# A change to a kernel

A Trainium2 kernel in Tile. Each change is traced through the code before it is run; then its result is given, and at the end why.

## The reference

~~~python
import math
import jax, jax.numpy as jnp
from jax import lax
import numpy as np
D_MODEL = 1024
BATCH = 1
SEQ = 2048
DEPTH = 1
HEAD_DIM = 64
CONV_WIDTH = D_MODEL // 2
CONV_GROUPS = CONV_WIDTH // HEAD_DIM
CONV_K = 3
LRU_WIDTH = D_MODEL
LRU_HEADS = LRU_WIDTH // HEAD_DIM
LRU_CONV_K = 4
LRU_C = 8.0
MIX_WIDTH = CONV_WIDTH + LRU_WIDTH
IN_COLS = 3 * CONV_WIDTH + 2 * LRU_WIDTH
D_FF = 4 * D_MODEL
EPS = 1e-6
kernel_name = "hymba_style_shortconv_rglru_block"
def rmsnorm(x, g):
    xf = x.astype(jnp.float32)
    y = xf * lax.rsqrt(jnp.mean(xf * xf, axis=-1, keepdims=True) + EPS)
    return (y * g.astype(jnp.float32)).astype(x.dtype)
def causal_dwconv(x, w):
    k_len = w.shape[0]
    s = x.shape[1]
    xp = jnp.pad(x, ((0, 0), (k_len - 1, 0), (0, 0)))
    y = w[0] * xp[:, 0:s]
    for k in range(1, k_len):
        y = y + w[k] * xp[:, k:k + s]
    return y
def block_diag_linear(x, w, b):
    bt, s, _ = x.shape
    xh = x.reshape(bt, s, LRU_HEADS, HEAD_DIM)
    y = jnp.einsum('bshi,hij->bshj', xh, w).reshape(bt, s, LRU_WIDTH)
    return y + b
def rg_lru(x, w_a, b_a, w_x, b_x, lam):
    r = jax.nn.sigmoid(block_diag_linear(x, w_a, b_a).astype(jnp.float32))
    i = jax.nn.sigmoid(block_diag_linear(x, w_x, b_x).astype(jnp.float32))
    log_a = -LRU_C * r * jax.nn.softplus(-lam.astype(jnp.float32))
    a = jnp.exp(log_a)
    mult = jnp.sqrt(-jnp.expm1(2.0 * log_a))
    bx = mult * (i * x.astype(jnp.float32))
    def combine(lhs, rhs):
        a1, b1 = lhs
        a2, b2 = rhs
        return a1 * a2, a2 * b1 + b2
    _, h = lax.associative_scan(combine, (a, bx), axis=1)
    return h.astype(x.dtype)
def setup_inputs(seed: int = 0) -> dict:
    key = jax.random.key(seed)
    ks = jax.random.split(key, 20)
    L = DEPTH
    nrm = jax.random.normal
    x = nrm(ks[0], (BATCH, SEQ, D_MODEL), jnp.float32)
    norm_mix_g = 1.0 + 0.02 * nrm(ks[1], (L, D_MODEL), jnp.float32)
    w_in = nrm(ks[2], (L, D_MODEL, IN_COLS), jnp.float32) * D_MODEL ** -0.5
    conv_w = nrm(ks[3], (L, CONV_K, CONV_WIDTH), jnp.float32) * CONV_K ** -0.5
    rnn_conv_w = nrm(ks[4], (L, LRU_CONV_K, LRU_WIDTH), jnp.float32) * LRU_CONV_K ** -0.5
    rnn_conv_b = 0.01 * nrm(ks[5], (L, LRU_WIDTH), jnp.float32)
    w_a = nrm(ks[6], (L, LRU_HEADS, HEAD_DIM, HEAD_DIM), jnp.float32) * HEAD_DIM ** -0.5
    b_a = 0.01 * nrm(ks[7], (L, LRU_WIDTH), jnp.float32)
    w_x = nrm(ks[8], (L, LRU_HEADS, HEAD_DIM, HEAD_DIM), jnp.float32) * HEAD_DIM ** -0.5
    b_x = 0.01 * nrm(ks[9], (L, LRU_WIDTH), jnp.float32)
    a_c = jax.random.uniform(ks[10], (L, LRU_WIDTH), jnp.float32, 0.9, 0.999)
    s = a_c ** (1.0 / LRU_C)
    lru_lambda = jnp.log(s) - jnp.log1p(-s)
    g_norm_conv = 1.0 + 0.02 * nrm(ks[11], (L, CONV_WIDTH), jnp.float32)
    g_norm_rnn = 1.0 + 0.02 * nrm(ks[12], (L, LRU_WIDTH), jnp.float32)
    w_out = nrm(ks[13], (L, MIX_WIDTH, D_MODEL), jnp.float32) * MIX_WIDTH ** -0.5
    norm_mlp_g = 1.0 + 0.02 * nrm(ks[14], (L, D_MODEL), jnp.float32)
    w_mlp_in = nrm(ks[15], (L, D_MODEL, D_FF), jnp.float32) * D_MODEL ** -0.5
    w_mlp_out = nrm(ks[16], (L, D_FF, D_MODEL), jnp.float32) * D_FF ** -0.5
    final_norm_g = 1.0 + 0.02 * nrm(ks[17], (D_MODEL,), jnp.float32)
    return {"x": x, "norm_mix_g": norm_mix_g, "w_in": w_in, "conv_w": conv_w,
            "rnn_conv_w": rnn_conv_w, "rnn_conv_b": rnn_conv_b,
            "w_a": w_a, "b_a": b_a, "w_x": w_x, "b_x": b_x,
            "lru_lambda": lru_lambda, "g_norm_conv": g_norm_conv,
            "g_norm_rnn": g_norm_rnn, "w_out": w_out, "norm_mlp_g": norm_mlp_g,
            "w_mlp_in": w_mlp_in, "w_mlp_out": w_mlp_out,
            "final_norm_g": final_norm_g}
def reference(x, norm_mix_g, w_in, conv_w, rnn_conv_w, rnn_conv_b, w_a, b_a,
              w_x, b_x, lru_lambda, g_norm_conv, g_norm_rnn, w_out,
              norm_mlp_g, w_mlp_in, w_mlp_out, final_norm_g):
    split_pts = [CONV_WIDTH, 2 * CONV_WIDTH, 3 * CONV_WIDTH,
                 3 * CONV_WIDTH + LRU_WIDTH]
    for l in range(DEPTH):
        h = rmsnorm(x, norm_mix_g[l])
        u = jnp.einsum('bsd,dc->bsc', h, w_in[l])
        gate_b, gate_c, v, x_r, g = jnp.split(u, split_pts, axis=-1)
        y_conv = gate_b * causal_dwconv(gate_c * v, conv_w[l])
        xr = causal_dwconv(x_r, rnn_conv_w[l]) + rnn_conv_b[l]
        y_rnn = rg_lru(xr, w_a[l], b_a[l], w_x[l], b_x[l], lru_lambda[l])
        y_rnn = y_rnn * jax.nn.gelu(g)
        y = jnp.concatenate([rmsnorm(y_conv, g_norm_conv[l]),
                             rmsnorm(y_rnn, g_norm_rnn[l])], axis=-1)
        x = x + jnp.einsum('bsc,cd->bsd', y, w_out[l])
        h = rmsnorm(x, norm_mlp_g[l])
        z = jnp.square(jax.nn.relu(jnp.einsum('bsd,df->bsf', h, w_mlp_in[l])))
        x = x + jnp.einsum('bsf,fd->bsd', z, w_mlp_out[l])
    return rmsnorm(x, final_norm_g)
_drawn_inputs = setup_inputs
def setup_inputs(seed=0):
    import zlib
    import numpy as np
    out = dict(_drawn_inputs(seed))
    spreads = {}
    factors = {'b_a': 28.086,
     'b_x': 21.869,
     'g_norm_conv': 82.129,
     'g_norm_rnn': 62.939,
     'norm_mlp_g': 13.776,
     'final_norm_g': 23.358}
    for name, (base, spread) in spreads.items():
        noise = np.random.default_rng([zlib.crc32(name.encode()), seed]).standard_normal(out[name].shape)
        drawn = base * np.exp(spread * noise) if base else spread * noise
        out[name] = __import__('jax').numpy.asarray(drawn.astype(out[name].dtype))
    for name, factor in factors.items():
        out[name] = (out[name] * factor).astype(out[name].dtype)
    return out
~~~

## The kernel

This version passes the check below. Parts that the changes do not touch are left out, as marked.

~~~python
from contextlib import ExitStack
import concourse.bass as bass
import concourse.tile as tile
from concourse import mybir
from concourse._compat import with_exitstack
from concourse.masks import make_identity
F32 = mybir.dt.float32
F32R = mybir.dt.float32r
AF = mybir.ActivationFunctionType
ALU = mybir.AluOpType
MUL, ADD, SUB, MAX = ALU.mult, ALU.add, ALU.subtract, ALU.max
P = 128
SEQ = 2048
D = 1024
KD = D // P
TB = 512
NB = SEQ // TB
NT = TB // P
NLRU = 8
NCONV = 4
COL_B, COL_C, COL_V, COL_X, COL_G = 0, 512, 1024, 1536, 2560
DFF = 4096
NS = DFF // 512
EPS = 1e-6
TSLOTS = 23
WSLOTS = 15
WARM = 6
AHEAD = 1
OUT_AHEAD = 2
# ... lines 30 to 33 left out
FETCHW = 4
LEADW = 2
ORDER = (1, 2, 6, 5, 7, 3, 4)
STEPS = {1: (0,), 2: (1,), 6: (2,), 5: (3,), 7: (4,)}
GROUPS = [("x%d" % p, COL_X + 256 * p, "g%d" % p, COL_G + 256 * p) for p in range(4)]
GROUPS += [("c%d" % p, COL_C + 256 * p, "v%d" % p, COL_V + 256 * p) for p in range(2)]
GROUPS += [("b0", COL_B, "b1", COL_B + 256)]
NG = len(GROUPS)
ROWS = [
# ... lines 43 to 67 left out
):
    nc = tc.nc
    V = nc.vector
# ... lines 71 to 73 left out
    w1 = w_mlp_in[0]
    w2 = w_mlp_out[0]
    outf = out[0]
    cp = ctx.enter_context(tc.tile_pool(name="cp", bufs=1))
    hp = ctx.enter_context(tc.tile_pool(name="hp", bufs=2))
    tp = ctx.enter_context(tc.tile_pool(name="tp", bufs=TSLOTS))
    wp = ctx.enter_context(tc.tile_pool(name="wp", bufs=WSLOTS))
    xp = ctx.enter_context(tc.tile_pool(name="xp", bufs=4))
    gp = ctx.enter_context(tc.tile_pool(name="gp", bufs=1))
    sp = ctx.enter_context(tc.tile_pool(name="sp", bufs=4))
    dp = ctx.enter_context(
        tc.tile_pool(name="dp", bufs=2, space=bass.MemoryType.DRAM)
    )
    psp = ctx.enter_context(
        tc.tile_pool(name="psp", bufs=4, space=bass.MemoryType.PSUM)
    )
    def temp(name, shape=(P, 2, TB), dt=F32):
        return tp.tile(list(shape), dt, tag="t", name=name)
    def wtile(name, shape=(P, 2, TB), dt=F32):
        return wp.tile(list(shape), dt, tag="w", name=name)
    def psum(name, shape=(P, 2, TB)):
        return psp.tile(list(shape), F32, tag="ps", name=name)
    def wide(name, extra=0):
        return xp.tile([P, 2, 2 * TB + extra], F32, tag="x", name=name)
    def duo(name, shape):
        t = xp.tile([P, 2] + list(shape[1:]), F32, tag="x", name=name)
        return [t[:, 0], t[:, 1]]
    def quad(name, shape, dt=F32):
        t = hp.tile([P, 4] + list(shape[1:]), dt, tag="h", name=name)
        return [t[:, n] for n in range(4)]
    def small(name):
        return sp.tile([P, NT], F32, tag=name, name=name)
    def load(dst, src):
        nc.sync.dma_start(dst, src)
    def spill(nm, t, queue=None):
        d = dp.tile(list(t.shape), F32, name="d_" + nm)
        (queue or nc.sync).dma_start(d, t)
        return d
    def spill_r(nm, t, queue):
        d = dp.tile(list(t.shape), F32, name="d_" + nm)
        queue.dma_start(d, t.bitcast(F32))
        return d
    def refill(nm, d, new=None):
        t = (new or temp)(nm, tuple(d.shape))
        nc.sync.dma_start(t, d)
        return t
    WSHAPE = (P, 4, 256)
    def halves(w, col):
        v = w[:, col : col + 256].rearrange("(k p) c -> p k c", p=P)
        return [v[:, 0:4, :], v[:, 4:8, :]]
    def rows_of(w, row):
        v = w[row : row + 256, :].rearrange("(j p) n -> p j n", p=P)
        return [v[:, 0:1, :], v[:, 1:2, :]]
# ... lines 127 to 140 left out
    def round_off(hi, src, lo):
        nc.scalar.copy(hi, src)
        latest[0] = V.tensor_tensor(lo, src, hi.bitcast(F32), SUB).ins
    latest = [None]
    def split_new(src, new, nm):
        shape = list(src.shape)
        hi = new(nm + "_hi", shape, F32R)
        lo = new(nm + "_lo", shape, F32R)
        round_off(hi, src, lo)
        return hi, lo
    def load_unit(u):
        if u < len(units) and u not in raws and u not in splits:
            nm, srcs, shape, _ = units[u]
            tiles = []
            for s in srcs:
                r = wtile("raw", shape)
                load(r, s)
                tiles.append(r)
            raws[u] = tiles
    def split_unit(u):
        if u >= len(units) or u in splits:
            return
        load_unit(u)
        rs = raws.pop(u)
        n = units[u][3]
        pairs = [split_new(r, wtile, "w") for r in rs]
# ... lines 167 to 172 left out
    def take(nm, ahead=AHEAD):
        u = cursor[0]
        assert units[u][0] == nm, (units[u][0], nm)
        cursor[0] += 1
        split_unit(u)
        for v in range(u + 1, u + ahead + 1):
            load_unit(v)
        if ahead:
            load_unit(u + ahead + 1)
        for v in range(u + 1, u + ahead + 1):
            split_unit(v)
        return splits.pop(u)
    def passes(s, m):
        return [(s[0], m[0]), (s[0], m[1]), (s[1], m[0])]
    def mm_cols(ps, w, h, j, ks):
        for k in ks:
            pl = passes(w, h(k))
            for i, (ws, hs) in enumerate(pl):
                nc.tensor.matmul(
                    ps[:, j, :],
                    ws[k // 4][:, k % 4, j * P : (j + 1) * P],
                    hs,
                    start=k == 0 and i == 0,
                    stop=k == KD - 1 and i == len(pl) - 1,
                )
    def col_products(nm, w, h):
        ps = psum("ps_" + nm[0])
        for ks in (range(4), range(4, KD)):
            for j in range(2):
                mm_cols(ps, w, h, j, ks)
        return ps
    def mm_rows(ps, y, w, j, t, first, final):
        pl = passes(y, w)
        for i, (ys, ws) in enumerate(pl):
            for half in range(2):
                nc.tensor.matmul(
                    ps[:, half, :],
                    ys[:, j, t * P : (t + 1) * P],
                    ws[j][:, 0, half * 512 : (half + 1) * 512],
                    start=first and i == 0,
                    stop=final and i == len(pl) - 1,
                )
    ident = cp.tile([P, P], F32, name="ident")
    make_identity(nc, ident)
    ones = cp.tile([P, P], F32, name="ones")
# ... lines 218 to 220 left out
    def x_rows(b, th, dh):
        r0 = b * TB + th * 256
        return x[r0 : r0 + 256, dh * 512 : dh * 512 + 512].rearrange(
            "(t p) d -> p t d", p=P
        )
    def load_x(b, ths=(0, 1)):
        for th in ths:
            for dh in range(2):
                xt[b, th, dh] = temp("x")
                load(xt[b, th, dh], x_rows(b, th, dh))
    def load_xt(b, qs=range(4)):
        for q in qs:
            xtt[b, q] = temp("xT")
            src = x_t[q * 256 : q * 256 + 256, b * TB : b * TB + TB]
            load(xtt[b, q], src.rearrange("(k p) s -> p k s", p=P))
    def load_xt_part(b, th):
        for q in range(2):
            r = temp("xT", (P, 4, 256))
            c0 = b * TB + th * 256
            src = x_t[q * 512 : q * 512 + 512, c0 : c0 + 256]
            xtt[b, q, th] = r
            load(r, src.rearrange("(k p) s -> p k s", p=P))
    def x_half(b, t, dh):
        return xt[b, t // 2, dh][:, t % 2, :]
    def gain(src):
        g = temp("gain", (P, D))
        load(g, src[None, :].broadcast_to([P, D]))
        return g
# ... lines 249 to 253 left out
    prm = cp.tile([P, o], F32, name="prm")
    def par(nm, i):
        return prm[:, off[nm] + i : off[nm] + i + 1]
# ... lines 257 to 263 left out
    warm = cp.tile([P, 1], F32, name="warm")
# ... lines 265 to 280 left out
    HALF = [slice(0, 512), slice(512, D)]
    def norm_tile(b, t, g):
# ... lines 283 to 293 left out
        return xs, root
    def squares(b, ts):
        s2 = [small("s2_%d" % i)[:, : len(ts)] for i in range(2)]
        for i in range(2):
            for k, t in enumerate(ts):
                xv = x_half(b, t, i)
                nc.scalar.activation(xv, xv, AF.Square, accum_out=s2[i][:, k : k + 1])
        return s2
    def norm_rows(s2, n, rs=None):
        if rs is None:
            rs = small("rs_x")[:, :n]
        V.tensor_add(s2[0], s2[0], s2[1])
        rstd_of(rs, s2[0], n)
        return rs
    def diagonal(rs, n):
        diag = temp("diag", (P, n, P))
        for k in range(n):
            V.tensor_scalar(diag[:, k, :], ident, rs[:, k : k + 1], None, MUL)
        return diag
    def spread(rs, n, diag=None):
        if diag is None:
            diag = diagonal(rs, n)
        ps = psum("bc", (P, n * P))
        nc.tensor.matmul(ps, ones, diag.rearrange("p n q -> p (n q)"), start=True, stop=True)
        return ps
    def scale_rows(r, k0, bc, n):
        for k in range(n):
            V.scalar_tensor_tensor(r[:, k, :], r[:, k, :], par("norm_mix_g", k0 + k), bc, MUL, MUL)
# ... lines 322 to 324 left out
    ):
        h0 = (
            hp.tile([P, KD, TB], F32R, tag="h", name="h_hi"),
            hp.tile([P, KD, TB], F32R, tag="h", name="h_lo"),
# ... lines 329 to 336 left out
        def first(th, q, ns=range(3)):
            for n in ns:
                a, b = ((0, 0), (0, 1), (1, 0))[n]
                for j in range(2):
                    for k in range(4):
                        nc.tensor.matmul(
                            start_x[:, j, 256 * th : 256 * th + 256],
                            w_first[a][q][:, k, j * P : (j + 1) * P],
                            h0[b][:, 4 * q + k, 256 * th : 256 * th + 256],
                            start=q == 0 and n == 0 and k == 0,
                            stop=q == 1 and n == 2 and k == 3,
                        )
# ... lines 349 to 369 left out
    l_neg = cp.tile(L8, F32, name="l_neg")
    l_abs = cp.tile(L8, F32, name="l_abs")
    l_u = cp.tile(L8, F32, name="l_u")
    l_d = cp.tile(L8, F32, name="l_d")
    l_w = cp.tile(L8, F32, name="l_w")
    l_w2 = cp.tile(L8, F32, name="l_w2")
    l_s = cp.tile(L8, F32, name="l_s")
    sp4 = cp.tile(L8, F32, name="sp4")
    sp8 = cp.tile(L8, F32, name="sp8")
# ... lines 379 to 393 left out
    halo = cp.tile([P, NLRU, 3], F32, name="halo")
    haloc = cp.tile([P, NCONV, 2], F32, name="haloc")
    state = cp.tile([P, NLRU, 1], F32, name="state")
    rs_next = cp.tile([P, 2, NT], F32, name="rs_next")
# ... lines 398 to 401 left out
        def __init__(self, b, rs):
            self.b = b
            self.rs = rs
            self.s2 = [small("s2_%d" % i) for i in range(2)]
        def part(self, n):
            th, dh = n // 2, n % 2
            r = temp("xq")
            load(r, x_rows(self.b, th, dh))
            for k in range(2):
                c = 2 * th + k
                nc.scalar.activation(
                    r[:, k], r[:, k], AF.Square, accum_out=self.s2[dh][:, c : c + 1]
                )
        def factors(self):
            norm_rows(self.s2, NT, self.rs)
        def spread(self, bc):
            nc.scalar.copy(bc, spread(self.rs, NT))
    class Lru:
        def __init__(self, c, new=temp):
            self.c = c
            self.j = c % 2
            self.new = new
# ... lines 424 to 472 left out
        def out(self, g, acc):
            V.tensor_mul(self.y, self.v, g[:, self.j, :])
            acc = add_sq(acc, self.y, self.v)
            return spill("y", self.y, nc.scalar), acc
    def add_sq(acc, y, q):
        nc.scalar.activation(q, y, AF.Square)
        if acc is None:
            return q
        V.tensor_add(acc, acc, q)
        return acc
    def load_gate(pr):
        raw = gp.tile([P, 2, 2, P], F32, name="gate_raw")
        nc.gpsimd.dma_start(raw, gate_w[:, 2 * pr : 2 * pr + 2])
        t = temp("gate", (P, 2, 2, 2, P), F32R)
        s = (t[:, 0], t[:, 1])
        round_off(s[0], raw, s[1])
        return s
    def new_xin(pr):
        xin = wide("xr_in", 3)
        nc.scalar.copy(xin[:, :, 0:3], halo[:, 2 * pr : 2 * pr + 2, :])
        return xin
    def keep_halo(pr, xin):
        nc.gpsimd.tensor_copy(halo[:, 2 * pr : 2 * pr + 2, :], xin[:, :, 2 * TB : 2 * TB + 3])
    def block(t, blk, at=0):
        return t[:, :, at + blk * TB : at + blk * TB + TB]
    def new_cv(pr):
        cv = wide("cv", 2)
        nc.scalar.copy(cv[:, :, 0:2], haloc[:, 2 * pr : 2 * pr + 2, :])
        return cv
# ... lines 502 to 518 left out
    def conv_out(u, acc):
        for j in range(2):
            acc = add_sq(acc, u[:, j, :], temp("q", (P, 2 * TB)))
        return acc
# ... lines 523 to 537 left out
    def split_y(y, nm, c0):
        hi = temp("y_hi", dt=F32R)
        lo = temp("y_lo", dt=F32R)
        for j in range(2):
            g = par(nm, c0 + j)
            nc.scalar.activation(hi[:, j, :], y[:, j, :], AF.Copy, scale=g)
            V.scalar_tensor_tensor(
                lo[:, j, :], y[:, j, :], g, hi[:, j, :].bitcast(F32), MUL, SUB
            )
        return (hi, lo)
    def fetch_y(ys, pr, blk):
        y = temp("y")
        for j in range(2):
            load(y[:, j, :], ys[2 * pr + j][:, blk * TB : blk * TB + TB])
        return y
    def weight_sums(a11, a12, a21, a22, tt=None):
        tt = V.tensor_tensor
        tt(a11, a11, a21, SUB)
        tt(a21, a21, a22, ADD)
        tt(a22, a22, a11, SUB)
        tt(a12, a12, a22, SUB)
        return {7: a11, 5: a21, 6: a22, 3: a12}
    def keep_sums(n):
        for i, t in weight_sums(*rawkept.pop(n)).items():
            kept[n, i] = spill("wk", t)
    def mixers_plain(h):
# ... lines 564 to 567 left out
        def both(nm, drain, blks=range(2), w=None):
            w = w or take(nm)
            for blk in blks:
                drain(blk, col_products(nm, w, h[blk]))
            return w
# ... lines 573 to 576 left out
            def drain_x(blk, ps):
                nc.scalar.copy(block(xin, blk, 3), ps)
            def drain_g(blk, ps):
                nc.scalar.activation(block(g, blk), ps, AF.Gelu_apprx_tanh)
# ... lines 581 to 641 left out
    class In:
        def __init__(self, n):
            self.n = n
            self.raw = {}
            self.ready = {}
        def fetch(self, i):
            ds = kept.pop((self.n, i))
            if i in (1, 2, 4):
                self.ready[i] = [wtile("wr", WSHAPE, F32R) for _ in range(2)]
                for t, d in zip(self.ready[i], ds):
                    nc.gpsimd.dma_start(t, d)
            else:
                self.raw[i] = refill("wk", ds, wtile)
        def prepare(self, i):
            if i in self.raw:
                self.ready[i] = split_new(self.raw.pop(i), wtile, "w")
        def multiply(self, i, H):
            block_product(self, self.ready.pop(i), i, H, "in")
    def block_product(s, w, i, H, nm):
        if i in (1, 2, 5):
# ... lines 662 to 682 left out
                        skip_group_check=i not in (1, 2, 5),
                    )
    class InLru(In):
        def drain(self, i):
            add = V.tensor_add
            if i == 1:
                self.xin = new_xin(self.n)
                nc.scalar.copy(block(self.xin, 0, 3), self.x)
            elif i == 2:
                add(block(self.xin, 0, 3), self.y, block(self.xin, 0, 3))
            elif i == 6:
                nc.scalar.copy(block(self.xin, 1, 3), self.x)
            elif i == 5:
                self.g = wide("g")
                nc.scalar.copy(block(self.g, 1), self.w)
            elif i == 7:
                add(block(self.g, 1), self.x, block(self.g, 1))
            elif i == 3:
                add(block(self.xin, 1, 3), self.w, block(self.xin, 1, 3))
                self.units = [Lru(2 * self.n + k, wtile) for k in range(2)]
                self.units[0].conv(self.xin)
                self.gw = load_gate(self.n)
            elif i == 4:
                nc.scalar.activation(block(self.g, 0), self.x, AF.Gelu_apprx_tanh)
                nc.scalar.activation(block(self.g, 1), block(self.g, 1), AF.Gelu_apprx_tanh)
    class InConv(In):
        def drain(self, i):
            add = V.tensor_add
            if i == 1:
                self.c = wide("gc")
                nc.scalar.copy(block(self.c, 0), self.x)
            elif i == 2:
                add(block(self.c, 0), self.y, block(self.c, 0))
            elif i == 6:
                nc.scalar.copy(block(self.c, 1), self.x)
            elif i == 5:
                self.cv = new_cv(self.n - 4)
                nc.scalar.copy(block(self.cv, 1, 2), self.w)
            elif i == 7:
                add(block(self.cv, 1, 2), self.x, block(self.cv, 1, 2))
            elif i == 3:
                add(block(self.c, 1), self.w, block(self.c, 1))
                V.tensor_mul(block(self.cv, 1, 2), block(self.cv, 1, 2), block(self.c, 1))
            elif i == 4:
                V.tensor_mul(block(self.cv, 0, 2), self.x, block(self.c, 0))
                self.u = conv_short(self.n - 4, self.cv)
    class InGate(In):
        def drain(self, i):
            def gated(u, blk, a):
                V.tensor_mul(block(u, blk), a, block(u, blk))
            def snap(ps):
                t = temp("snap")
                nc.scalar.copy(t, ps)
                return t
            def plus(t, ps):
                V.tensor_add(t, ps, t)
                return t
            u = self.us
            if i == 1:
                self.t0 = snap(self.x)
            elif i == 2:
                gated(u[0], 0, plus(self.t0, self.y))
            elif i == 6:
                self.t1 = snap(self.x)
            elif i == 5:
                self.t2 = snap(self.w)
            elif i == 7:
                gated(u[1], 1, plus(self.t2, self.x))
            elif i == 3:
                gated(u[0], 1, plus(self.t1, self.w))
            elif i == 4:
                gated(u[1], 0, self.x)
    def mixers_blocks(H, more):
        G = [InLru(n) for n in range(4)] + [InConv(n) for n in (4, 5)] + [InGate(6)]
        seq = [(n, i) for n in range(2) for i in ORDER[:2]]
        seq += [(n, i) for n in range(2) for i in ORDER[2:]]
        seq += [(n, i) for n in range(2, NG) for i in ORDER]
        acc = None
        accA = None
        ysB = []
        for n in range(-FETCHW, len(seq)):
            for m, sums in ((n + FETCHW, True), (n + FETCHW - 1, False)):
                if 0 <= m < len(seq) and (seq[m][1] not in (1, 2, 4)) == sums:
                    G[seq[m][0]].fetch(seq[m][1])
            m = n + LEADW
            if 0 <= m < len(seq):
                G[seq[m][0]].prepare(seq[m][1])
            if n < 0:
                continue
            s, i = seq[n]
            if s == 6 and i == 1:
                G[6].us = [G[4].u, G[5].u]
            G[s].multiply(i, H)
            G[s].drain(i)
            more(n)
            if 1 <= s <= 4:
                p = G[s - 1]
                for step in ({6: (0,), 5: (1, 2), 7: (3, 4)} if s == 1 else STEPS).get(i, ()):
                    if step == 0:
                        p.units[0].gate(p.gw)
                        p.units[1].conv(p.xin)
                    elif step == 1:
                        p.units[0].scan()
                    elif step == 2:
                        p.units[1].gate(p.gw)
                        y, acc = p.units[0].out(p.g, acc)
                        ysB.append(y)
                    elif step == 3:
                        p.units[1].scan()
                    else:
                        y, acc = p.units[1].out(p.g, acc)
                        ysB.append(y)
            if s == 6 and i == 6:
                rB = stats(acc, D, "B")
                fetched = [fetch_y(ysB, pr, 0) for pr in range(2)]
            if s == 6 and i == 7:
                early = split_y(fetched[0], "g_norm_rnn", 0)
            if s == 6 and i == 3:
                accA = conv_out(G[4].u, accA)
        accA = conv_out(G[5].u, accA)
        return G[6].us, ysB, accA, rB, fetched, early
    class Up:
        def __init__(self, s):
            self.s = s
            self.ready = {}
            self.out = {}
        def load(self, fs=range(2)):
            v = w1[:, 512 * self.s : 512 * self.s + 512].rearrange(
                "(h k p) (f c) -> f h p k c", p=P, h=2, f=2
            )
            for f in fs:
                pair = duo("w1", WSHAPE)
                for h in range(2):
                    load(pair[h], v[f, h])
                if f == 0:
                    self.a11, self.a12 = pair
                else:
                    self.a21, self.a22 = pair
        def sums(self, i):
            tt = V.tensor_tensor
            if i == 6:
                self.s3 = wtile("s3", WSHAPE)
                tt(self.s3, self.a11, self.a21, SUB)
                tt(self.a21, self.a21, self.a22, ADD)
                self.s2 = self.a11
                tt(self.s2, self.a21, self.a11, SUB)
            if i == 3:
                tt(self.a12, self.a12, self.s2, SUB)
        def prepare(self, i):
            src = {1: "a11", 2: "a12", 6: "s2", 5: "a21", 7: "s3", 3: "a12", 4: "a22"}[i]
            self.ready[i] = split_new(getattr(self, src), wtile, "w")
        def multiply(self, i, H):
            block_product(self, self.ready.pop(i), i, H, "up")
        def drain(self, i, Z):
            def snap(ps):
                t = wtile("snap")
                nc.scalar.copy(t, ps)
                return t
            def square(t):
                V.scalar_tensor_tensor(t, t, 0.0, t, MAX, MUL)
            def keep(nm, t):
                Z[self.s, nm] = spill("z", t)
            tt = V.tensor_tensor
            if i == 1:
                self.c11 = snap(self.x)
            elif i == 2:
                V.tensor_add(self.c11, self.y, self.c11)
                square(self.c11)
                keep(1, self.c11)
            elif i == 6:
                self.c12 = snap(self.x)
            elif i == 5:
                self.c22 = snap(self.w)
            elif i == 7:
                V.tensor_add(self.c22, self.x, self.c22)
                square(self.c22)
                keep(4, self.c22)
            elif i == 3:
                V.tensor_add(self.c12, self.w, self.c12)
                square(self.c12)
                s3 = temp("z3")
                tt(s3, self.c11, self.c12, SUB)
                keep(7, s3)
                tt(self.c12, self.c12, self.c22, ADD)
                keep(5, self.c12)
                self.z2 = temp("z2")
                tt(self.z2, self.c12, self.c11, SUB)
                keep(6, self.z2)
            elif i == 4:
                c21 = wtile("snap")
                nc.scalar.activation(c21, self.x, AF.Relu)
                nc.scalar.activation(c21, c21, AF.Square)
                keep(2, c21)
                z4 = temp("z4")
                tt(z4, c21, self.z2, SUB)
                keep(3, z4)
    def w2_quarters(a):
        v = w2[512 * a : 512 * a + 512, :].rearrange("(f j p) (e n) -> f e p j n", p=P, f=2, e=2)
        return {11: v[0, 0], 21: v[1, 0], 12: v[0, 1], 22: v[1, 1]}
    W2 = {}
    def w2_sums(job):
        a, p = job // 2, job % 2
        v = w2[512 * a : 512 * a + 512, :].rearrange("(f j p) n -> j p f n", p=P, f=2)[p]
        ts = duo("w2", (P, D))
        tt = V.tensor_tensor
        b11, b21, b12, b22 = (t[:, e * TB : e * TB + TB] for e in range(2) for t in ts)
        for f in range(2):
            nc.gpsimd.dma_start(ts[f], v[:, f])
        tt(b22, b22, b12, SUB)
        tt(b12, b12, b11, SUB)
        tt(b11, b11, b22, ADD)
        tt(b21, b21, b11, SUB)
        for i, t in ((7, b22), (5, b12), (6, b11), (4, b21)):
            if p == 0:
                W2[a, i] = dp.tile([P, 2, TB], F32, name="d_w2")
            nc.gpsimd.dma_start(W2[a, i][:, p], t)
    class Down:
        def __init__(self, b):
            self.b = b
            self.z = {}
            self.w = {}
            self.ready = {}
        def fetch(self, i, a, Z):
            self.z[i, a] = refill("z", Z[a, i])
            if a % 2 == 0:
                self.w[i, a], self.w[i, a + 1] = duo("w2", (P, 2, TB))
            t = self.w[i, a]
            if i in (1, 2, 3):
                load(t, w2_quarters(a)[{1: 11, 2: 21, 3: 22}[i]])
            else:
                load(t, W2[a, i])
        def prepare(self, i, a):
            self.ready[i, a] = (
                split_new(self.z.pop((i, a)), wtile, "z"),
                split_new(self.w.pop((i, a)), wtile, "w"),
            )
        def multiply(self, i, a, ts=range(NT)):
            z, w = self.ready[i, a]
            if a == 0 and i in (1, 2, 5):
                ps = [psum("dn") for _ in range(2)]
                if i == 1:
                    self.x = ps
                elif i == 2:
                    self.y = ps
                else:
                    self.v = ps
            ps = {2: "y", 5: "v", 3: "v"}.get(i, "x")
            ps = getattr(self, ps)
            pl = passes(z, w)
            for t in ts:
                for p in range(2):
                    for n, (zs, ws) in enumerate(pl):
                        nc.tensor.matmul(
                            ps[t // 2][:, t % 2, :],
                            zs[:, p, t * P : (t + 1) * P],
                            ws[:, p, :],
                            start=i in (1, 2, 5) and a == 0 and p == 0 and n == 0,
                            stop=a == NS - 1 and p == 1 and n == len(pl) - 1,
                            skip_group_check=i not in (1, 2, 5),
                        )
        def drain(self, i):
            b = self.b
            def add(b, dh, ps):
                for th in range(2):
                    V.tensor_add(xt[b, th, dh], ps[th], xt[b, th, dh])
            if i == 1:
                add(b, 0, self.x)
            elif i == 2:
                add(b, 0, self.y)
            elif i == 6:
                add(b, 1, self.x)
            elif i == 5:
                add(b + 1, 1, self.v)
            elif i == 7:
                add(b + 1, 1, self.x)
            elif i == 3:
                add(b, 1, self.v)
            elif i == 4:
                add(b + 1, 0, self.x)
    def finish_squares(b, t, ss, dhs):
        for i in dhs:
            sq = temp("sq", (P, TB))
            nc.scalar.activation(sq, x_half(b, t, i), AF.Square, accum_out=ss[:, i : i + 1])
    def finish_tile(b, t, gfin, ss=None, queues=None):
        rs = small("rs")[:, 0:1]
        if ss is None:
            ss = small("ss")
            finish_squares(b, t, ss, range(2))
        else:
            finish_squares(b, t, ss, (0,))
        V.tensor_add(ss[:, 0:1], ss[:, 0:1], ss[:, 1:2])
        rstd_of(rs, ss[:, 0:1], 1)
        r0 = b * TB + t * P
        for i, sl in enumerate(HALF):
            xv = x_half(b, t, i)
            V.scalar_tensor_tensor(xv, xv, rs, gfin[:, sl], MUL, MUL)
            (queues or (nc.gpsimd, nc.gpsimd))[i].dma_start(outf[r0 : r0 + P, sl], xv)
    def finish(b):
        gfin = gain(final_norm_g)
        for t in range(NT):
            finish_tile(b, t, gfin)
    def w_out_rows(b, ysB, rB, ys, during, early):
        blk = b % 2
        po = [psum("po") for _ in range(NT)]
        for pr in range(4):
            w = take("oB%d" % pr, ahead=OUT_AHEAD)
            if pr < 2:
                ys.append(fetch_y(ysB, pr + 2, blk))
            y = early if pr == 0 else split_y(ys[pr], "g_norm_rnn", 2 * pr)
            during(pr)
            for t in range(NT):
                for j in range(2):
                    mm_rows(po[t], y, w, j, t, pr == 0 and j == 0, pr == 3 and j == 1)
        for t in range(NT):
            for dh in range(2):
                xv = x_half(b, t, dh)
                V.scalar_tensor_tensor(xv, po[t][:, dh], rB[blk][:, t : t + 1], xv, MUL, ADD)
    def turn(xs, t, r):
        ps = psum("tps", (P, KD, P))
        for k in range(KD):
            nc.tensor.transpose(ps[:, k, :], xs[:, k // 4, k % 4 * P : (k % 4 + 1) * P], ident)
        for q in range(4):
            nc.scalar.copy(r[q][:, :, t * P : (t + 1) * P], ps[:, 2 * q : 2 * q + 2, :])
    def split_conv(us, blk):
        return [split_y(block(us[pr], blk), "g_norm_conv", 2 * pr) for pr in range(2)]
    def w_out_conv(b, ys, rA, ahead, after):
        blk = b % 2
        gmlp = gain(norm_mlp_g[0])
        ws = [take("oA0", ahead=ahead), take("oA1", ahead=0)]
        xs = []
        for t in range(NT):
            po = psum("po")
            for pr in range(2):
                for j in range(2):
                    mm_rows(po, ys[pr], ws[pr], j, t, pr == 0 and j == 0, pr == 1 and j == 1)
            for dh in range(2):
                xv = x_half(b, t, dh)
                V.scalar_tensor_tensor(xv, po[:, dh], rA[blk][:, t : t + 1], xv, MUL, ADD)
            x_n, root = norm_tile(b, t, gmlp)
            xs.append(x_n)
            if t % 2:
                for dh in range(2):
                    keep_x[b, t // 2, dh] = spill("x2", xt[b, t // 2, dh], nc.gpsimd)
            if t > 1:
                with tc.issue_after(root):
                    after(t - 2, xs[t - 2])
        return xs[2:]
    class Operands:
        def __init__(self):
            self.H = {}
        def set(self, i, hi, lo):
            self.H[i] = (hi, lo)
        def first_two(self, i, src):
            if i not in self.H:
                w = hp.tile([P, 2, 4, TB], F32R, tag="h", name="H%d" % i)
                self.w = w
                self.set(i, lambda k: w[:, 0, k], lambda k: w[:, 1, k])
                self.q = 0
            q = self.q
            ks = slice(2 * q, 2 * q + 2)
            round_off(self.w[:, 0, ks], src, self.w[:, 1, ks])
            self.q += 1
        def begin(self, i):
            hl = [[temp("H%d" % i, dt=F32R) for _ in range(2)] for _ in range(2)]
            self.set(
                i,
                lambda k: hl[0][k // 2][:, k % 2, :],
                lambda k: hl[1][k // 2][:, k % 2, :],
            )
            return hl
        def put(self, hl, src, sl=slice(None)):
            for q in range(2):
                round_off(hl[0][q][:, :, sl], src[q][:, :, sl], hl[1][q][:, :, sl])
    def prepare_second():
        rows = Rows(1, small("rs_x"))
        for n in range(4):
            rows.part(n)
        load_xt(1)
        rows.factors()
        bc = temp("bcs", (P, TB))
        rows.spread(bc)
        his, los = [], []
        for q in range(4):
            r = xtt[1, q]
            scale_rows(r, 2 * q, bc, 2)
            hi, lo = split_new(r, temp, "h1")
            his.append(hi)
            los.append(lo)
        h[1] = lambda k: (his[k // 2][:, k % 2, :], los[k // 2][:, k % 2, :])
    h = [lambda k: (h0[0][:, k, :], h0[1][:, k, :]), None]
    keep_x = {}
    for b in range(0, NB, 2):
        more = b + 2 < NB
        if b == 0:
            us, ysB, accA, rB, fetched, early = mixers_plain(h)
        else:
            with tc.manual_schedule(engines={nc.tensor.engine}):
                us, ysB, accA, rB, fetched, early = mixers_blocks(ops.H, finish_operands)
        load_x(b)
        raw0 = [temp("raw0") for _ in range(4)]
        w_out_rows(b, ysB, rB, fetched, lambda pr: None, early)
        rA = stats(accA, 512, "A")
        load_x(b + 1)
        fetched = [fetch_y(ysB, pr, 1) for pr in range(2)]
        early = split_y(fetched[0], "g_norm_rnn", 0)
        xs = w_out_conv(b, split_conv(us, 0), rA, 2, lambda t, xs: turn(xs, t, raw0))
        ysA = split_conv(us, 1)
        ups = [Up(s) for s in range(NS)]
        ops = Operands()
        def during(pr):
            if pr < 2:
                turn(xs[pr], 2 + pr, raw0)
            else:
                for q in range(2):
                    ops.first_two(pr - 1, raw0[2 * pr - 4 + q])
            if pr == 3:
                ups[0].load((0,))
        w_out_rows(b + 1, ysB, rB, fetched, during, early)
        raw1 = [temp("raw1") for _ in range(4)]
        t2 = [wtile("T2") for _ in range(2)]
        his = {}
        def rest(t, xs):
            turn(xs, t, raw1)
            sl = slice(t * P, (t + 1) * P)
            for q in range(2):
                t1 = raw0[q][:, :, sl]
                V.tensor_tensor(t1, raw1[q][:, :, sl], t1, SUB)
                V.tensor_tensor(t2[q][:, :, sl], raw1[2 + q][:, :, sl], t1, SUB)
                V.tensor_tensor(raw0[2 + q][:, :, sl], raw0[2 + q][:, :, sl], t2[q][:, :, sl], SUB)
            if t == 0:
                his[6], his[5] = ops.begin(6), ops.begin(5)
            ops.put(his[6], t2, sl)
            ops.put(his[5], raw0[:2], sl)
        with tc.manual_schedule(engines={nc.tensor.engine}):
            Z = {}
            seq = [(s, i) for s in range(3) for i in ORDER[:2]]
            seq += [(s, i) for s in range(3) for i in ORDER[2:]]
            seq += [(s, i) for s in range(3, NS) for i in ORDER]
            down = Down(b)
            jobs = list(range(2 * NS))
            dseq = [(i, a) for i in ORDER for a in range(NS)]
            for n in range(-LEAD1, len(seq)):
                if n == 0:
                    xs = w_out_conv(b + 1, ysA, rA, 1, rest)
                m = n + LEAD1
                if m < len(seq):
                    s, i = seq[m]
                    ups[s].prepare(i)
                    if i in (3, 4):
                        if s == 0:
                            ups[i - 2].load((1,))
                        elif not more and s + 2 < NS:
                            ups[s + 2].load((i - 3,))
                        elif more and s == 1 and i == 3:
                            ups[3].load((0,))
                        elif more and s > 1 and s + i - 2 < NS:
                            ups[s + i - 2].load((4 - i,))
                m = n + SUMS1
                if 0 <= m < len(seq):
                    ups[seq[m][0]].sums(seq[m][1])
                if n == -LEAD1:
                    ups[1].load((0,))
                    ups[2].load((0,))
                    ups[0].load((1,))
                if n < 0:
                    continue
                s, i = seq[n]
                ups[s].multiply(i, ops.H)
                ups[s].drain(i, Z)
                if more and s > 1 and i in (1, 6, 7) and n > 12 and jobs:
                    w2_sums(jobs.pop(0))
                if n == 0:
                    rest(2, xs[0])
                if n == 1:
                    rest(3, xs[1])
                if n == 2:
                    for q in range(2):
                        V.tensor_tensor(raw1[q], raw1[2 + q], raw1[q], SUB)
                    ops.put(ops.begin(7), raw1[:2])
                if n == 3:
                    ops.put(ops.begin(3), raw1[2:])
                if n == 4:
                    ops.put(ops.begin(4), raw0[2:])
                if s == NS - 1 and i in (5, 7, 3, 4):
                    m = (5, 7, 3, 4).index(i)
                    if m < FETCH2:
                        down.fetch(*dseq[m], Z)
                    if i in (3, 4):
                        down.prepare(*dseq[i - 3])
            R = None
            for n in range(len(dseq) - (0 if more else 2)):
                m = n + LEAD2
                if 1 < m < len(dseq):
                    down.prepare(*dseq[m])
                m = n + FETCH2
                if m < len(dseq):
                    down.fetch(*dseq[m], Z)
                i, a = dseq[n]
                down.multiply(i, a)
                if a == NS - 1:
                    down.drain(i)
                if a == 2 and i in (1, 6, 5, 4):
                    bb, dh = {1: (b, 0), 6: (b, 1), 5: (b + 1, 1), 4: (b + 1, 0)}[i]
                    for th in range(2):
                        xt[bb, th, dh] = refill("x2", keep_x[bb, th, dh])
                if (i, a) == (4, 0):
                    finish(b)
                if more:
                    if (i, a) == (5, 0):
                        load_xt(2)
                        ops2 = Operands()
                    if (i, a) == (6, 1):
                        diags = [diagonal(rs_next[:, k, :], NT) for k in range(2)]
                    if (i, a) == (6, 4):
                        bcs = [temp("bcs", (P, TB)) for _ in range(2)]
                        for k in range(2):
                            nc.scalar.copy(bcs[k], spread(rs_next[:, k, :], NT, diags[k]))
                    if i == 7 and a < 4:
                        r0 = [xtt[2, q] for q in range(4)]
                        scale_rows(r0[a], 2 * a, bcs[0], 2)
                        ops2.first_two(1 + a // 2, r0[a])
                    if (i, a) == (7, 4):
                        load_xt(3)
                    if i == 3 and a < 4:
                        r1 = [xtt[3, q] for q in range(4)]
                        scale_rows(r1[a], 2 * a, bcs[1], 2)
                    if i == 3 and a in (5, 6):
                        q = a - 5
                        V.tensor_tensor(r0[q], r1[q], r0[q], SUB)
                    if i == 4 and a in (0, 1):
                        if a == 0:
                            T2 = [temp("T2") for _ in range(2)]
                        V.tensor_tensor(T2[a], r1[2 + a], r0[a], SUB)
                        V.tensor_tensor(r0[2 + a], r0[2 + a], T2[a], SUB)
                        V.tensor_tensor(r1[a], r1[2 + a], r1[a], SUB)
                    if i == 4 and a == 3:
                        ops2.put(ops2.begin(6), T2)
                    if i == 4 and a == 5:
                        ops2.put(ops2.begin(5), r0[:2])
            if not more:
                gfin = gain(final_norm_g)
                ends = [small("ss") for _ in range(NT)]
                for t in range(NT):
                    finish_squares(b + 1, t, ends[t], (1,))
                for t in range(NT):
                    for i, a in dseq[-2:]:
                        down.multiply(i, a, (t,))
                    xv = x_half(b + 1, t, 0)
                    V.tensor_add(xv, down.x[t // 2][:, t % 2], xv)
                    finish_tile(b + 1, t, gfin, ends[t], (nc.sync, nc.scalar))
        if more:
            finish(b + 1)
            ops = ops2
            def finish_operands(n):
                if n == 0:
                    ops.put(ops.begin(7), r1[:2])
                if n == 1:
                    ops.put(ops.begin(3), r1[2:])
                if n == 2:
                    ops.put(ops.begin(4), r0[2:])
_INS = ["x", "norm_mix_g", "w_in", "conv_w", "rnn_conv_w", "rnn_conv_b", "w_a", "b_a",
        "w_x", "b_x", "lru_lambda", "g_norm_conv", "g_norm_rnn", "w_out", "norm_mlp_g",
        "w_mlp_in", "w_mlp_out", "final_norm_g"]
_ARGS = ["x", "w_in", "w_out", "norm_mlp_g", "w_mlp_in", "w_mlp_out", "final_norm_g",
         "x_t", "params", "gate_w"]
_OUTS = [((1, 2048, 1024), "float32")]
def _lay_out(inputs):
    import numpy as _np
    a = {n: _np.asarray(inputs[n]) for n in _INS}
    a["x_t"] = a["x"][0].T
    a["params"] = _np.concatenate([a[n].reshape(-1, P) for n, _ in ROWS]).T
    g = _np.zeros((P, NLRU, 2, P), _np.float32)
    for n, nm in enumerate(("w_a", "w_x")):
        w = a[nm][0].reshape(NLRU, 2, 64, 64)
        for e in range(2):
            s = slice(64 * e, 64 * e + 64)
            g[s, :, n, s] = w[:, e].transpose(1, 0, 2)
    a["gate_w"] = g
    return a
def kernel(**inputs):
    import numpy as _np
    import concourse.bacc as _bacc
    import concourse.tile as _tile
    from concourse import mybir as _mybir
    from concourse.bass_utils import run_bass_kernel_spmd as _run
    nc = _bacc.Bacc("TRN2", target_bir_lowering=False, num_devices=1, dynamic_dma_scratch_size=2048)
    laid = _lay_out(inputs)
    arrays, args = {}, []
    for name in _ARGS:
        a = _np.ascontiguousarray(laid[name])
        arrays[f"in_{name}_dram"] = a
        args.append(nc.dram_tensor(f"in_{name}_dram", a.shape, _mybir.dt.from_np(a.dtype), kind="ExternalInput").ap())
    for i, (shape, dtype) in enumerate(_OUTS):
        dt = _mybir.dt.from_np(_np.dtype(dtype))
        args.append(nc.dram_tensor(f"out_{i}_dram", shape, dt, kind="ExternalOutput").ap())
    with _tile.TileContext(nc) as tc:
        block_kernel(tc, *args)
    r = _run(nc, [arrays], core_ids=[0])
    return r.results[0]["out_0_dram"]
~~~

## The check

Each version is built for the chip and then run in the instruction-level simulator with its race detector on. The run must end, and the outputs must be finite and agree with the reference within bounds. A version can fail by a data race, a semaphore race, a deadlock, NaN or inf, wrong values, a read of memory that it has not written, or a refusal by the build. The simulator fills memory that was never written with NaN and refuses most reads of bytes that still belong to an earlier tile. Tile gives a tile its slot at its first write; tiles of one tag take their slots in the order in which the code first writes them, while other ready work may be reordered; a deadlock over slots is found when the kernel is built.

## Change 1, to the kernel above

~~~diff
--- before.py
+++ after.py
@@ -880,10 +880,9 @@
         v = w2[512 * a : 512 * a + 512, :].rearrange("(f j p) (e n) -> f e p j n", p=P, f=2, e=2)
         return {11: v[0, 0], 21: v[1, 0], 12: v[0, 1], 22: v[1, 1]}
     W2 = {}
-    def w2_sums(job):
+    def w2_sums(job, ts):
         a, p = job // 2, job % 2
         v = w2[512 * a : 512 * a + 512, :].rearrange("(f j p) n -> j p f n", p=P, f=2)[p]
-        ts = duo("w2", (P, D))
         tt = V.tensor_tensor
         b11, b21, b12, b22 = (t[:, e * TB : e * TB + TB] for e in range(2) for t in ts)
         for f in range(2):
@@ -1149,8 +1148,8 @@
                 s, i = seq[n]
                 ups[s].multiply(i, ops.H)
                 ups[s].drain(i, Z)
-                if more and s > 1 and i in (1, 6, 7) and n > 12 and jobs:
-                    w2_sums(jobs.pop(0))
+                if more and s > 1 and i in (1, 5) and n > 12 and jobs:
+                    w2_sums(jobs.pop(0), duo("w2", (P, D)))
                 if n == 0:
                     rest(2, xs[0])
                 if n == 1:
@@ -1188,6 +1187,10 @@
                 if (i, a) == (4, 0):
                     finish(b)
                 if more:
+                    if n in (3, 6) and jobs:
+                        ts = quad("w2", (P, D))
+                        for k in (0, 2):
+                            w2_sums(jobs.pop(0), ts[k : k + 2])
                     if (i, a) == (5, 0):
                         load_xt(2)
                         ops2 = Operands()
~~~

### Trace

1. Hunks, in order.
 - `w2_sums(job, ts)` no longer allocates. The caller passes two [P, 1024] F32 views.
 - The Up loop calls it on `i in (1, 5)` instead of `(1, 6, 7)`, with `duo("w2", (P, D))`, pool `xp`, tag "x", 4 slots.
 - The Down loop adds, at `n in (3, 6)`, one `quad("w2", (P, D))`, pool `hp`, tag "h", 2 slots. Two jobs are popped per visit, on views 0:2 and 2:4.

2. Are the quad views legal? `quad` makes [P, 4, 1024] F32, which is 16384 bytes per partition. The existing h tiles `[P, KD, TB]` are 8·512·4 = 16384 bytes, so the slot does not grow. `t[:, n]` is [P, 1024], and `dma_start(ts[f], v[:, f])` fills all of it from a [P, 1024] source. The halves `t[:, e * TB : e * TB + TB]` are the same 512-column slices as under `duo`. The four `tt` operations are VectorE on SBUF, all starting at partition 0, so the quadrants agree. The operands are legal.

3. Does tag "h" have room during Down? For b=0 the latest h tiles are H1 and H2 from `ops.first_two`. The other operands come from `ops.begin`, which uses `temp`. The products that read H are all issued in the Up loop, before `down.multiply`. The quads at n=3 and n=6 follow in tag order. Next are `ops2.first_two(1 + a // 2, ...)` at `i == 7`, dseq index 32 onward. Each quad is released by its own sums and DMA writes, which need nothing from later h tiles. No slot cycle appears.

4. Does moving the duo to i=5 jam tag "x"? For a middle s, the w1 pairs live are pair 0 and pair 1 of s and pair 0 of s+1. `prepare(3)` ends pair 0 of s before pair 1 of s+1 is needed, and `prepare(4)` ends pair 1 of s before pair 0 of s+2. Three are held, and a w2 duo is transient in the fourth. Its release depends only on its own loads, sums and stores. This closes by that count, with fewer duos than before.

5. Are all 16 jobs still done? `jobs = list(range(2 * NS))` gives 0 to 15. In `seq`, n=0..5 are i=1,2 for s=0..2. s=0 then has n=6..10, s=1 has 11..15, and s=2 has 16..20 in order 6,5,7,3,4. s=3..7 take seven each, n=21..55.
 - s=2: i=1 was at n=4, excluded by `n > 12`. i=5 at n=17 runs job 0.
 - s=3: i=1 at n=21 and i=5 at n=24 run jobs 1 and 2.
 - s=4..7: two each, jobs 3 to 10.
 The Up loop therefore runs 11 jobs. The old condition offered 2 + 5·3 = 17 visits for 16 jobs, so it emptied the list.

6. How many does Down take? At n=3, `for k in (0, 2)` pops jobs 11 and 12. At n=6 it pops 13 and 14. No other line pops, so 11 + 4 = 15 and job 15 stays in the list. `jobs` is rebuilt at b=2, but `more` is then false, so both call sites are skipped.

7. What does job 15 own? a = 7, p = 1. Job 14 (a=7, p=0) executes `W2[a, i] = dp.tile([P, 2, TB], ...)` for i = 7, 5, 6, 4 and writes `W2[a, i][:, 0]`. The half `[:, 1]` is written only by p=1, job 15. The dictionary key exists, so tracing raises no KeyError.

8. Who reads that half? `Down.fetch` runs `load(t, W2[a, i])` over the whole [P, 2, TB] tile for i in 6, 5, 7, 4. For (6, 7), dseq index 23, it brings in p=1. `prepare` splits it with `round_off`, and `multiply` uses `ws[:, p, :]` for p=1. `drain(6)` then adds `self.x` into `xt[b, th, 1]`, which `finish(b)` scales and stores. DRAM that was never written is filled with NaN.

9. Are the relocated jobs early enough? Jobs 11 to 14 are coded at n=3 and 6. The first W2 fetch is index 16, coded at n = 16 − FETCH2. The prologue offers only four early fetches (`m` in 0..3), so FETCH2 is at most 4 if no fetch is missed, which puts that fetch at n=12 or later. The writes precede the reads. The constant's own line is left out, as is part of `block_product`; neither can write W2.

10. Weighing: space, slots and order close. The omitted job is certain on every schedule, and no printed line supplies the missing half of W2[7, 6/5/7/4]. The root is a read of unwritten DRAM. The tile exists and is half written, so the load should run and deliver the NaN fill, which would first show as NaN in the split weights and then in the output. A report as an unwritten read is the nearest alternative.

Verdict before the run: it produces NaN or inf (chance of passing: 3 in 100).

### Result

The version produced NaN or inf.

~~~text
NonfiniteError: d_w2_6324 has 65536 nan elements, 50%
~~~

## Trying a fix

Steps 6 to 8 found it. A `d_w2` tile is [P, 2, TB], so 131072 elements; the message's 65536 and 50% are one `p` half, which fits a=7, where job 15 should fill `[:, 1]`. The repair must run that job before its fetches; Down's next visit suits the change.

~~~diff
--- before.py
+++ after.py
@@ -1188,7 +1188,7 @@
                     finish(b)
                 if more:
-                    if n in (3, 6) and jobs:
+                    if n in (3, 6, 9) and jobs:
                         ts = quad("w2", (P, D))
-                        for k in (0, 2):
+                        for k in (0, 2)[: len(jobs)]:
                             w2_sums(jobs.pop(0), ts[k : k + 2])
                     if (i, a) == (5, 0):
~~~

Up runs 11 jobs and Down now 2 + 2 + 1, which makes 16, so both halves of every `d_w2` tile are written. Job 15 is coded at n = 9, before the first `W2` fetch. The new risk is a third quad on the two slots of tag "h". For its slot it waits only for an earlier quad's own sums and stores, and the next h tile comes at n = 32. Its unused half is never read, so the risk is small. Chance of passing: 92 in 100.

The patched version passed the check.

The run confirms that with the sixteenth job done the check passes and the third quad causes no slot deadlock; nothing was run on a chip. The patch cures the fault and keeps both of the change's moves, giving up one more "h" allocation, half unused. That n = 9 comes before the first `W2` fetch rests, as in step 9, on the left-out value of `FETCH2`. No other place needs mending.

## Why change 1 failed

The deciding rule is that a tile filled in parts needs every part's writer to run before a load takes the whole. That each half of a `W2` tile has its own job comes from the code; that unwritten memory holds NaN comes from the check. Before the change, 17 visits for 16 jobs protected these lines, and `and jobs` absorbed the surplus. A chip would be harmed too (not run): the load would bring whatever bytes lie in that DRAM into the weights, giving wrong values in the output.

The trace in hindsight. Step 6 decided it by its count, and step 7 tied the missing job to its half. One false place, in step 10: the NaN "would first show as NaN in the split weights". The message reports it on the DRAM tile itself, ahead of any split. The doubt there, whether a report as an unwritten read would come instead, is settled: the report was of nan elements. Step 9 rested on the left-out line of `FETCH2`, and only inferred its bound. The slot arguments of steps 3 and 4 held: a deadlock over slots is found at the build, and this version got past it to the NaN; the patched version, with the same duos and one quad more, built too.

To carry over. When a work list is drained by guarded pops and the guards or pop sites move, count the pops over all trips against the list's length: `and jobs` hides a surplus visit, and nothing in the loops reports a leftover job; here it showed only when the part that it should have written was read.
